# A change to a kernel

A Trainium2 kernel in Tile. Each change is traced through the code before it is run; then its result is given, and at the end why.

## The reference

~~~python
import jax, jax.numpy as jnp
from jax import lax
import numpy as np
D_MODEL = 1024
BATCH = 1
SEQ = 512
DEPTH = 2
CHUNK = 64
N_MIXERS = 2
N_A_LAYERS = (DEPTH + 1) // 2
N_B_LAYERS = DEPTH // 2
SGU_CHUNK = 2 * CHUNK
SGU_HALF = D_MODEL
SGU_GROUPS = 16
SGU_GROUP_DIM = SGU_HALF // SGU_GROUPS
RWKV_HEAD_DIM = 64
RWKV_HEADS = D_MODEL // RWKV_HEAD_DIM
DECAY_LORA = 64
AAA_LORA = 64
GATE_LORA = 160
GN_EPS = 64e-5
N_SHIFT_MIX = 6
FFN_DIM = 2816
CONV_WIDTH = 3
RMS_EPS = 1e-6
kernel_name = "hybrid_sgu_rwkv7_convffn_trunk"
def rms_norm(x, g):
    xf = x.astype(jnp.float32)
    y = xf * lax.rsqrt(jnp.mean(xf * xf, axis=-1, keepdims=True) + RMS_EPS)
    return (y * g.astype(jnp.float32)).astype(x.dtype)
def sgu_mixer(h, w_in, b_in, g_v, w_s, b_s, w_out):
    B, S, _ = h.shape
    z = jax.nn.gelu(h @ w_in + b_in, approximate=False)
    u, v = jnp.split(z, 2, axis=-1)
    v = rms_norm(v, g_v)
    n_blk = S // SGU_CHUNK
    v = v.reshape(B, n_blk, SGU_CHUNK, SGU_GROUPS, SGU_GROUP_DIM)
    causal = jnp.tril(jnp.ones((SGU_CHUNK, SGU_CHUNK), dtype=bool))
    w_causal = jnp.where(causal[None], w_s, 0)
    v = jnp.einsum('gts,bnsgc->bntgc', w_causal, v) + b_s.T[None, None, :, :, None]
    y = u * v.reshape(B, S, SGU_HALF)
    return y @ w_out
def token_shift(x):
    return jnp.pad(x, ((0, 0), (1, 0), (0, 0)))[:, :-1]
def wkv7_scan(r, w, k, v, a, b):
    B, S, H, N = r.shape
    def step(state, inp):
        r_t, w_t, k_t, v_t, a_t, b_t = inp
        sa = jnp.einsum('bhvk,bhk->bhv', state, a_t)
        state = (state * w_t[:, :, None, :]
                 + sa[..., None] * b_t[:, :, None, :]
                 + v_t[..., None] * k_t[:, :, None, :])
        y_t = jnp.einsum('bhvk,bhk->bhv', state, r_t)
        return state, y_t
    xs = tuple(jnp.swapaxes(t, 0, 1) for t in (r, w, k, v, a, b))
    s0 = jnp.zeros((B, H, N, N), jnp.float32)
    _, ys = lax.scan(step, s0, xs)
    return jnp.swapaxes(ys, 0, 1)
def rwkv7_mixer(h, mu, w_r, w_k, w_v, w_o, w0, w1, w2, a0, a1, a2,
                g1, g2, k_k, k_a, r_k, ln_w, ln_b):
    B, S, D = h.shape
    H, N = RWKV_HEADS, RWKV_HEAD_DIM
    f32 = jnp.float32
    xx = token_shift(h) - h
    xr = h + xx * mu[0]
    xw = h + xx * mu[1]
    xk = h + xx * mu[2]
    xv = h + xx * mu[3]
    xa = h + xx * mu[4]
    xg = h + xx * mu[5]
    r = xr @ w_r
    k = xk @ w_k
    v = xv @ w_v
    w = -jax.nn.softplus(-(w0 + jnp.tanh(xw @ w1) @ w2)) - 0.5
    a = jax.nn.sigmoid(a0 + (xa @ a1) @ a2)
    g = jax.nn.sigmoid(xg @ g1) @ g2
    def heads(t):
        return t.reshape(B, S, H, N).astype(f32)
    kk = heads(k * k_k)
    kk = kk * lax.rsqrt(jnp.maximum(jnp.sum(kk * kk, -1, keepdims=True), 1e-24))
    k = k * (1 + (a - 1) * k_a)
    r_h, k_h, v_h, a_h = heads(r), heads(k), heads(v), heads(a)
    decay = jnp.exp(-jnp.exp(heads(w)))
    y = wkv7_scan(r_h, decay, k_h, v_h, -kk, kk * a_h)
    mean = jnp.mean(y, -1, keepdims=True)
    var = jnp.mean(jnp.square(y - mean), -1, keepdims=True)
    y = ((y - mean) * lax.rsqrt(var + GN_EPS)).reshape(B, S, D)
    y = y * ln_w.astype(f32) + ln_b.astype(f32)
    bonus = jnp.sum(r_h * k_h * r_k.astype(f32), -1, keepdims=True) * v_h
    y = (y + bonus.reshape(B, S, D)).astype(h.dtype)
    return (y * g) @ w_o
def conv_ffn(h, w_up, conv_w, conv_b, w_down):
    S = h.shape[1]
    z = h @ w_up
    zp = jnp.pad(z, ((0, 0), (CONV_WIDTH - 1, 0), (0, 0)))
    z = sum(zp[:, j:j + S] * conv_w[j] for j in range(CONV_WIDTH)) + conv_b
    gate, val = jnp.split(z, 2, axis=-1)
    return (jax.nn.silu(gate) * val) @ w_down
def setup_inputs(seed: int = 0) -> dict:
    key = jax.random.key(seed)
    ks = iter(jax.random.split(key, 40))
    f32 = jnp.float32
    def nrm(shape, scale):
        return jax.random.normal(next(ks), shape, f32) * scale
    def gain(shape):
        return 1.0 + 0.05 * jax.random.normal(next(ks), shape, f32)
    D, NA, NB = D_MODEL, N_A_LAYERS, N_B_LAYERS
    H2, F2 = 2 * SGU_HALF, 2 * FFN_DIM
    return {
        "x": nrm((BATCH, SEQ, D), 1.0),
        "norm_mix_g": gain((DEPTH, D)),
        "norm_ffn_g": gain((DEPTH, D)),
        "norm_final_g": gain((D,)),
        "sgu_w_in": nrm((NA, D, H2), D ** -0.5),
        "sgu_b_in": nrm((NA, H2), 0.02),
        "sgu_g_v": gain((NA, SGU_HALF)),
        "sgu_w_s": nrm((NA, SGU_GROUPS, SGU_CHUNK, SGU_CHUNK), 0.5 * SGU_CHUNK ** -0.5),
        "sgu_b_s": gain((NA, SGU_GROUPS, SGU_CHUNK)),
        "sgu_w_out": nrm((NA, SGU_HALF, D), SGU_HALF ** -0.5),
        "rwkv_mu": jax.random.uniform(next(ks), (NB, N_SHIFT_MIX, D), f32),
        "rwkv_w_r": nrm((NB, D, D), D ** -0.5),
        "rwkv_w_k": nrm((NB, D, D), D ** -0.5),
        "rwkv_w_v": nrm((NB, D, D), D ** -0.5),
        "rwkv_w_o": nrm((NB, D, D), D ** -0.5),
        "rwkv_w0": jax.random.uniform(next(ks), (NB, D), f32, minval=-6.0, maxval=-1.0),
        "rwkv_w1": nrm((NB, D, DECAY_LORA), 0.1 * D ** -0.5),
        "rwkv_w2": nrm((NB, DECAY_LORA, D), 0.1 * DECAY_LORA ** -0.5),
        "rwkv_a0": nrm((NB, D), 0.1),
        "rwkv_a1": nrm((NB, D, AAA_LORA), 0.1 * D ** -0.5),
        "rwkv_a2": nrm((NB, AAA_LORA, D), 0.1 * AAA_LORA ** -0.5),
        "rwkv_g1": nrm((NB, D, GATE_LORA), D ** -0.5),
        "rwkv_g2": nrm((NB, GATE_LORA, D), GATE_LORA ** -0.5),
        "rwkv_k_k": 0.85 + 0.05 * jax.random.normal(next(ks), (NB, D), f32),
        "rwkv_k_a": gain((NB, D)),
        "rwkv_r_k": nrm((NB, RWKV_HEADS, RWKV_HEAD_DIM), 0.1),
        "rwkv_ln_w": gain((NB, D)),
        "rwkv_ln_b": nrm((NB, D), 0.02),
        "ffn_w_up": nrm((DEPTH, D, F2), D ** -0.5),
        "ffn_conv_w": nrm((DEPTH, CONV_WIDTH, F2), CONV_WIDTH ** -0.5),
        "ffn_conv_b": nrm((DEPTH, F2), 0.02),
        "ffn_w_down": nrm((DEPTH, FFN_DIM, D), FFN_DIM ** -0.5),
    }
def reference(x, norm_mix_g, norm_ffn_g, norm_final_g,
              sgu_w_in, sgu_b_in, sgu_g_v, sgu_w_s, sgu_b_s, sgu_w_out,
              rwkv_mu, rwkv_w_r, rwkv_w_k, rwkv_w_v, rwkv_w_o,
              rwkv_w0, rwkv_w1, rwkv_w2, rwkv_a0, rwkv_a1, rwkv_a2,
              rwkv_g1, rwkv_g2, rwkv_k_k, rwkv_k_a, rwkv_r_k, rwkv_ln_w, rwkv_ln_b,
              ffn_w_up, ffn_conv_w, ffn_conv_b, ffn_w_down):
    h = x
    for i in range(DEPTH):
        hn = rms_norm(h, norm_mix_g[i])
        j = i // N_MIXERS
        if i % N_MIXERS == 0:
            h = h + sgu_mixer(hn, sgu_w_in[j], sgu_b_in[j], sgu_g_v[j],
                              sgu_w_s[j], sgu_b_s[j], sgu_w_out[j])
        else:
            h = h + rwkv7_mixer(hn, rwkv_mu[j], rwkv_w_r[j], rwkv_w_k[j], rwkv_w_v[j], rwkv_w_o[j],
                                rwkv_w0[j], rwkv_w1[j], rwkv_w2[j],
                                rwkv_a0[j], rwkv_a1[j], rwkv_a2[j],
                                rwkv_g1[j], rwkv_g2[j], rwkv_k_k[j], rwkv_k_a[j], rwkv_r_k[j],
                                rwkv_ln_w[j], rwkv_ln_b[j])
        h = h + conv_ffn(rms_norm(h, norm_ffn_g[i]), ffn_w_up[i], ffn_conv_w[i],
                         ffn_conv_b[i], ffn_w_down[i])
    return rms_norm(h, norm_final_g)
_drawn_inputs = setup_inputs
def setup_inputs(seed=0):
    import zlib
    import numpy as np
    out = dict(_drawn_inputs(seed))
    spreads = {}
    factors = {'sgu_b_in': 3.023,
     'sgu_g_v': 4.26,
     'rwkv_w1': 8.0,
     'rwkv_w2': 8.0,
     'rwkv_a0': 3.486,
     'rwkv_a1': 8.0,
     'rwkv_a2': 8.0,
     'rwkv_ln_w': 2.834,
     'rwkv_ln_b': 8.0,
     'ffn_conv_b': 2.958}
    for name, (base, spread) in spreads.items():
        noise = np.random.default_rng([zlib.crc32(name.encode()), seed]).standard_normal(out[name].shape)
        drawn = base * np.exp(spread * noise) if base else spread * noise
        out[name] = __import__('jax').numpy.asarray(drawn.astype(out[name].dtype))
    for name, factor in factors.items():
        out[name] = (out[name] * factor).astype(out[name].dtype)
    return out
~~~

## The kernel

This version passes the check below. Parts that the changes do not touch are left out, as marked.

~~~python
import math
from contextlib import ExitStack
import numpy as np
import concourse.bacc as bacc
import concourse.bass as bass
import concourse.tile as tile
from concourse import mybir
from concourse.bass_utils import run_bass_kernel_spmd
F32 = mybir.dt.float32
F32R = mybir.dt.float32r
AF = mybir.ActivationFunctionType
ALU = mybir.AluOpType
AX = mybir.AxisListType
PSUM = bass.MemoryType.PSUM
DRAM = bass.MemoryType.DRAM
P = 128
D = 1024
KT = 8
T = 512
NF = 22
C = 64
NCH = T // C
RMS_EPS = 1e-6
GN_EPS = 64e-5
C1 = -0.5 * math.exp(-0.5)
RATES = ((1.0, 6), (1.2, 6, 0.5), (1, 1, 0.8))
BANKS = dict(mm=3, aux=3, e=1, us=1)
PARAMS = [
    ("norm_mix_g", 16), ("norm_ffn_g", 16), ("norm_final_g", 8), ("b_u", 8), ("mu", 48),
    ("w0", 8), ("a0", 8), ("k_k", 8), ("k_a", 8), ("r_k", 8), ("ln_w", 8), ("ln_b", 8),
    ("conv_w", 264), ("conv_b", 88),
]
POFF, _o = {}, 0
for _n, _c in PARAMS:
    POFF[_n] = _o
    _o += _c
NPAR = _o
COFF = dict(ident=0, bones=128, center=256, masks=384, smask=512, causal=768, blk2=896, one=898)
NCST = 899
def constants():
    c = np.zeros((P, NCST), np.float32)
    i = np.arange(P)
    same = (i[:, None] // C) == (i[None, :] // C)
    c[:, 0:128] = np.eye(P)
    c[:, 128:256] = same
    c[:, 256:384] = np.eye(P) - same / C
    s, t = (i % C)[:, None], np.arange(C)[None, :]
    c[:, 384:448] = s < t
    c[:, 448:512] = s <= t
    c[:, 512:768] = (np.arange(256) % C != 0)[None, :]
    c[:, 768:896] = i[:, None] <= i[None, :]
    c[:, 896:898] = (i[:, None] // C) == np.arange(2)[None, :]
    c[:, 898] = 1.0
    return c
def layout(inp):
    f = {k: np.asarray(v) for k, v in inp.items()}
    def cols(a):
        return a.reshape(-1, P).T
    def tile_m(w):
        k, m = w.shape
        return w.reshape(k // P, P, m // P, P).transpose(2, 1, 0, 3).reshape(m // P, P, (k // P) * P)
    def tile_k(w):
        n = w.shape[1] // 512
        return w.reshape(4, 2, P, n, 512).transpose(3, 0, 2, 1, 4).reshape(n, 4, P, 1024)
    a = {}
    a["xT"] = f["x"][0].T.reshape(KT, P, T)
# ... lines 67 to 79 left out
    a["wk"] = tile_m(f["rwkv_w_k"][0])
    a["wo"] = tile_m(f["rwkv_w_o"][0])
    l1 = [f[n][0].reshape(KT, P, 64).transpose(1, 0, 2) for n in ("rwkv_w1", "rwkv_a1")]
    g1 = f["rwkv_g1"][0].reshape(KT, P, 160).transpose(1, 0, 2)
# ... lines 84 to 95 left out
    a["cst"] = constants()
    return {k: np.ascontiguousarray(v) for k, v in a.items()}
class Emit:
    def __init__(self, ctx, tc, A, out):
        self.tc, self.nc, self.A, self.out = tc, tc.nc, A, out
        nc = tc.nc
        self.gp = gp = ctx.enter_context(tc.tile_pool(name="gp", bufs=1))
        self.wp = ctx.enter_context(tc.tile_pool(name="wp", bufs=2))
        self.xr = ctx.enter_context(tc.tile_pool(name="xring", bufs=1))
        self.cst = gp.tile([P, NCST], F32, name="cst")
        self.par = gp.tile([P, NPAR], F32, name="par")
        self.hz = [gp.tile([P, T + 1], F32, name=f"h{k}") for k in range(KT)]
# ... lines 108 to 114 left out
        self.ps = ctx.enter_context(tc.tile_pool(name="ps", bufs=1, space=PSUM))
        self.n = self.turn = 0
        self.x = []
    def c(self, name, w, rows=slice(0, P)):
        return self.cst[rows, COFF[name]:COFF[name] + w]
    def p(self, name, j):
        o = POFF[name] + j
        return self.par[:, o:o + 1]
    def uid(self, s):
        self.n += 1
        return f"{s}_{self.n}"
    def acc(self, tag=None):
        if tag is None:
            self.turn = 1 - self.turn
            tag = ("mm", "aux")[self.turn]
        return self.ps.tile([P, T], F32, tag=tag, bufs=BANKS[tag], name=self.uid(tag))
    def dense_steps(self, acc, w, xs, c0=0, step=2):
        for k in range(0, len(xs), step):
            self.dense(acc, w, xs[k:k + step], first=k == 0, last=k + step >= len(xs), c0=c0 + k * P)
            yield
    def split(self, pool, src, shape, tag, bufs=None, scale=None, rows=None, lo_eng=None):
        nc = self.nc
        hi = pool.tile(shape, F32R, tag=tag + "h", bufs=bufs, name=self.uid(tag + "h"))
        lo = pool.tile(shape, F32R, tag=tag + "l", bufs=bufs, name=self.uid(tag + "l"))
        r = slice(0, P) if rows is None else slice(0, rows)
        n = src.shape[-1]
        if scale is None:
            nc.scalar.copy(hi[r, :n], src)
            (lo_eng or nc.vector).tensor_tensor(lo[r, :n], src, hi[r, :n].bitcast(F32), ALU.subtract)
        else:
            nc.scalar.activation(hi[r, :n], src, AF.Copy, scale=scale)
            nc.vector.scalar_tensor_tensor(lo[r, :n], src, scale, hi[r, :n].bitcast(F32), ALU.mult, ALU.subtract)
        return hi, lo
    def weights(self, src, n=1024, rows=P, part=512):
        w = self.wp.tile([P, 1024], F32, tag="w32", bufs=2, name=self.uid("w32"))
        self.nc.sync.dma_start(w[:rows, :n], src)
        return part, [self.split(self.wp, w[:rows, c:min(c + part, n)], [P, 512], "w", bufs=3, rows=rows)
                      for c in range(0, n, part)]
    @staticmethod
    def wcols(w, c, n, rows=slice(None)):
        part, t = w
        i, o = divmod(c, part)
        return t[i][0][rows, o:o + n], t[i][1][rows, o:o + n]
    def mm3(self, acc, w, x, first, last):
        mm = self.nc.tensor.matmul
        (wh, wl), (xh, xl) = w, x
        mm(acc, wh, xh, start=first, stop=False)
        mm(acc, wh, xl, start=False, stop=False)
        mm(acc, wl, xh, start=False, stop=last)
    def dense(self, acc, w, xs, ncol=P, first=True, last=True, c0=0):
        for k, x in enumerate(xs):
            self.mm3(acc, self.wcols(w, c0 + k * ncol, ncol), x, first and k == 0, last and k == len(xs) - 1)
    def operand(self, src, scale=None, lo_eng=None):
        return self.split(self.xr, src, [P, T], "mx", bufs=10, scale=scale, lo_eng=lo_eng)
    def absorb(self, k, gain):
        nc = self.nc
        if k == 0:
            self.x = []
        if gain is not None:
            self.x.append(self.operand(self.h[k], scale=self.p(*gain[:1], gain[1] + k)))
        if k == 0:
            self.ss = self.gp.tile([P, T], F32, tag="ss", bufs=1, name=self.uid("ss"))
            nc.scalar.activation(self.ss, self.h[k], AF.Square)
        else:
            sq = self.gp.tile([P, T], F32, tag="sq", bufs=2, name=self.uid("sq"))
            nc.scalar.activation(sq, self.h[k], AF.Square)
            (nc.vector if k == KT - 1 else nc.gpsimd).tensor_tensor(self.ss, self.ss, sq, ALU.add)
    def rstd(self):
# ... lines 183 to 186 left out
        r = self.gp.tile([P, 4], F32, tag="rt", bufs=1, name=self.uid("rt"))
# ... lines 188 to 192 left out
        rb = self.gp.tile([P, T], F32, tag="rb", bufs=1, name=self.uid("rb"))
        nc.scalar.copy(rb, z)
        return r, rb
    def rsqrt(self, pool, out, src, scale, eps):
        nc = self.nc
        n = src.shape[-1]
        m = pool.tile([P, n], F32, tag=f"rs{n}", bufs=2, name=self.uid("rs"))
        nc.vector.tensor_scalar(m, src, scale, eps, ALU.mult, ALU.add)
        nc.gpsimd.tensor_tensor(out, m, self.mhalf.to_broadcast([P, n]), ALU.pow)
    def sgu(self, gain):
        nc, tc, A = self.nc, self.tc, self.A
        with ExitStack() as ctx:
            sp = ctx.enter_context(tc.tile_pool(name="sgu", bufs=1))
            x = self.x
            r, rb = self.rstd()
            bvg = sp.tile([P, 2, D], F32, name="bvg")
            nc.sync.dma_start(bvg, A["bvg"].unsqueeze(0).to_broadcast([P, 2, D]))
            bs = sp.tile([P, KT, P], F32, name="bs")
# ... lines 211 to 213 left out
            ws = sp.tile([P, 16, P], F32, name="ws")
# ... lines 215 to 218 left out
            vt = [sp.tile([P, D], F32, name=f"vt{b}") for b in range(4)]
            ssv = sp.tile([P, 2, 4], F32, name="ssv")
            junk = sp.tile([P, 512], F32, name="junk")
# ... lines 222 to 236 left out
            sv = sp.tile([P, 4], F32, name="sv")
            rv = sp.tile([P, 4], F32, name="rv")
# ... lines 239 to 243 left out
            for m in range(KT):
# ... lines 245 to 247 left out
                u = sp.tile([P, T], F32, tag="u", bufs=3, name=self.uid("u"))
# ... lines 249 to 256 left out
                t = sp.tile([P, T], F32, tag="sg", bufs=2, name=self.uid("sg"))
# ... lines 258 to 267 left out
    def ffn(self, l, gain):
        nc, tc, A = self.nc, self.tc, self.A
        with ExitStack() as ctx:
            fp = ctx.enter_context(tc.tile_pool(name=f"ffn{l}", bufs=1))
            x = self.x
            _, rb = self.rstd()
            zs = [fp.tile([P, T + 2], F32, name=f"z{i}") for i in range(4)]
# ... lines 275 to 278 left out
            def cw(j, i):
                return self.p("conv_w", (l * 3 + j) * 44 + i)
            for j in range(NF):
                cv = []
                for i in (j, NF + j):
# ... lines 284 to 289 left out
                    c = fp.tile([P, T], F32, tag="cv", bufs=4, name=self.uid("cv"))
# ... lines 291 to 304 left out
    def final(self, gain):
        nc, tc = self.nc, self.tc
        with ExitStack() as ctx:
            fp = ctx.enter_context(tc.tile_pool(name="fin", bufs=1))
            _, rb = self.rstd()
            for k in range(KT):
                o = fp.tile([P, T], F32, tag="o", bufs=3, name=self.uid("o"))
                nc.vector.scalar_tensor_tensor(o, self.h[k], self.p("norm_final_g", k), rb, ALU.mult, ALU.mult)
                nc.sync.dma_start(self.out[k], o)
    def dump(self, gain):
        for k in range(KT):
            self.nc.sync.dma_start(self.out[k], self.h[k])
    def rwkv(self, gain):
        nc, tc, A = self.nc, self.tc, self.A
        V, S, G = nc.vector, nc.scalar, nc.gpsimd
        with ExitStack() as ctx:
            r = self.r = type("Rwkv", (), {})()
            dp = r.dp = ctx.enter_context(tc.tile_pool(name="rdram", bufs=1, space=DRAM))
            r.hd = [dp.tile([P, T], F32, name=f"hd{p}") for p in range(KT)]
            r.gd = [dp.tile([4, P, T], F32, name=f"gd{g}") for g in range(2)]
            r.std = dp.tile([NCH, P, KT, 2, P], F32, name="std")
            r.lpd = dp.tile([NCH, 2, KT, C, P], F32, name="lpd")
            r.btd = dp.tile([NCH, P, KT, 2, C], F32, name="btd")
            r.vtd = dp.tile([NCH, P, KT, C], F32, name="vtd")
            rp = ctx.enter_context(tc.tile_pool(name="rw", bufs=1))
            dpar = rp.tile([P, 6, KT], F32, name="dpar")
            omu = rp.tile([P, 48], F32, name="omu")
            r.gc = rp.tile([P, KT, NCH], F32, name="gc")
            r.rt = [rp.tile([P, 4, T], F32, name=f"rt{g}") for g in range(2)]
            def pr(name):
                return self.par[:, POFF[name]:POFF[name] + KT]
# ... lines 336 to 343 left out
            xp = ctx.enter_context(tc.tile_pool(name="mix", bufs=1))
            r.lr = [xp.tile([P, T], F32R, name="lrh"), xp.tile([P, T], F32R, name="lrl")]
            def mix(i, k):
                j = i * KT + k
                t = xp.tile([P, T], F32, tag="mt", bufs=2, name=self.uid("mt"))
                S.activation(t, self.hz[k][:, 0:T], AF.Copy, scale=self.p("mu", j))
                V.scalar_tensor_tensor(t, self.h[k], omu[:, j:j + 1], t, ALU.mult, ALU.add)
                return self.operand(t, lo_eng=G)
            r.mix = mix
            with ExitStack() as actx:
                self.rwkv_first(r, omu, actx.enter_context(tc.tile_pool(name="first", bufs=1)))
            self.rwkv_main(r, ctx, gain)
    def rwkv_first(self, r, omu, ep):
        nc, A = self.nc, self.A
        V, S, G = nc.vector, nc.scalar, nc.gpsimd
# ... lines 359 to 361 left out
        def tmp(tag, bufs, w=T):
            return ep.tile([P, w], F32, tag=tag, bufs=bufs, name=self.uid(tag))
        def lowrank(src, n, scales, rows=P):
            w32 = self.wp.tile([P, 1024], F32, tag="w32", bufs=2, name=self.uid("w32"))
            nc.sync.dma_start(w32[:, 0:KT * n], src)
            wk = w32[:, 0:KT * n].rearrange("p (k j c) -> p k j c", k=KT, j=len(scales))
            for j, sc in enumerate(scales):
                V.tensor_tensor(wk[:, :, j], wk[:, :, j], sc.unsqueeze(2).to_broadcast([P, KT, n // len(scales)]), ALU.mult)
            w = 512, [self.split(self.wp, w32[:, c:c + 512], [P, 512], "w", bufs=3) for c in range(0, KT * n, 512)]
            a = self.acc()
            self.dense(a[0:n], w, hx, ncol=n)
            return a[0:n]
        lw = [lowrank(A["l1"], P, [f[:, :, 1], f[:, :, 4]]) for f in (om, mu)]
        _, rb = self.rstd()
        def shifted(now, before, n):
            t, u = tmp("lt", 2), tmp("lu", 2, T + 1)
            G.memset(u[:, 0:1], 0.0)
            V.tensor_tensor(t[0:n], now, rb[0:n], ALU.mult)
            V.tensor_tensor(u[0:n, 1:], before, rb[0:n], ALU.mult)
            G.tensor_tensor(t[0:n], t[0:n], u[0:n, 0:T], ALU.add)
            return t
# ... lines 383 to 422 left out
    def rwkv_main(self, r, ctx, gain):
        nc, tc, A = self.nc, self.tc, self.A
        V, S, G = nc.vector, nc.scalar, nc.gpsimd
        h0, h1 = slice(0, 64), slice(64, 128)
        H = (h0, h1)
        std, lpd, btd, vtd, rt, gc, dq = r.std, r.lpd, r.btd, r.vtd, r.rt, r.gc, r.dq
        U = 4
        W2 = U * C
        ip = ctx.enter_context(tc.tile_pool(name="invert", bufs=1))
        ctx = ctx.enter_context(ExitStack())
        ep = ctx.enter_context(tc.tile_pool(name="pairs", bufs=1))
        def tile_(shape, tag, bufs):
            return ep.tile(shape, F32, tag=tag, bufs=bufs, name=self.uid(tag))
        def tmp(tag, bufs, w=W2):
            return tile_([P, w], tag, bufs)
        def c3(t):
            return t.rearrange("p (c t) -> p c t", t=C)
        def bc(t, n):
            return t.unsqueeze(2).to_broadcast([t.shape[0], t.shape[1], n])
        ks, xk, xv, done, vdone = {}, [], [], set(), set()
        l2 = [ep.tile([P, D], F32R, name=f"l2{t}") for t in "hl"]
        w32 = self.wp.tile([P, 1024], F32, tag="w32", bufs=2, name=self.uid("w32"))
# ... lines 445 to 449 left out
        def keys():
            xk.extend(r.mix(2, k) for k in range(KT))
            for m in range(KT):
                w = self.weights(A["wk"][m])
                a = self.acc("mm")
                yield from self.dense_steps(a, w, xk)
                ks[m] = tmp("key", KT, T)
                S.copy(ks[m], a)
                yield
        def values():
            for j in range(2):
                xv.extend(r.mix(3, k) for k in range(4 * j, 4 * j + 4))
                yield
            for m in range(KT):
                g, i = divmod(m, 4)
                w = self.weights(A["wv"][m])
                a = self.acc("mm")
                yield from self.dense_steps(a, w, xv)
                v = tmp("v", 2, T)
                S.copy(v, a)
                vt = tile_([P, NCH, C], "vt", 2)
                q = self.acc("mm")
                for b in range(4):
                    nc.tensor.matmul(q[:, b * P:(b + 1) * P], v[:, b * P:(b + 1) * P], self.c("center", P),
                                     start=True, stop=True)
                q4 = q.rearrange("p (b h f) -> p b h f", b=4, h=2)
                for hd in range(2):
                    for par in range(2):
                        S.copy(vt[H[1 - hd], par::2, :], q4[H[par], :, hd, :])
                nc.sync.dma_start(vtd[:, :, m].rearrange("c p f -> p c f"), vt)
                while m not in done:
                    yield
                q = self.acc("mm")
                nc.tensor.matmul(q, self.c("bones", P), rt[g][:, i, :], start=True, stop=True)
                b = rt[g][:, i, :]
                V.tensor_tensor(b, q, v, ALU.mult)
                S.activation(b, b, AF.Identity, bias=self.p("ln_b", m))
                vdone.add(m)
                yield
        def decay(p, hf, u):
            cols, ch = slice(hf * W2, (hf + 1) * W2), slice(hf * U, (hf + 1) * U)
            k = ks[p][:, cols]
            th, u.ta = tmp("t1", 3), tmp("t1", 3)
            for j, x in enumerate((th, u.ta)):
                a = self.acc(("e", "us")[j])
                self.mm3(a[:, 0:W2], [t[H[j], p * P:(p + 1) * P] for t in l2], [t[H[j], cols] for t in r.lr], True, True)
                S.activation(x, a[:, 0:W2], AF.Tanh, scale=0.5, bias=dq(j, p))
            u.kn = tmp("t4", 4)
            S.activation(u.kn, k, AF.Copy, scale=dq(2, p))
            V.tensor_scalar(th, th, 1.0, None, ALU.add)
            yield
            cum = tmp("t2", 2)
            V.tensor_tensor_scan(cum, self.c("smask", W2), th, 0.0, ALU.mult, ALU.add)
            u.gt = tile_([P, U, C + 1], "gt", 2)
            G.memset(u.gt[:, :, 0:1], 1.0)
            S.activation(u.gt[:, :, 1:], c3(cum), AF.Exp, scale=C1)
            u.ei = tmp("t3", 2)
            S.activation(u.ei, cum, AF.Exp, scale=-C1)
            V.tensor_copy(gc[:, p, ch], u.gt[:, :, C])
            yield
            sq = tmp("t2", 2)
            S.activation(sq, u.kn, AF.Square)
            q = self.acc("aux")
            for b in range(U // 2):
                nc.tensor.matmul(q[:, 2 * b:2 * b + 2], sq[:, b * P:(b + 1) * P], self.c("blk2", 2),
                                 start=True, stop=True)
            u.n2 = tile_([P, 2, U], "n2", 2)
            G.memset(u.n2, 1.0)
            for hd in range(2):
                for par in range(2):
                    V.tensor_scalar(u.n2[H[hd], hd, par::2], q[H[par], hd:U:2], 1e-24, None, ALU.max)
            V.reciprocal(u.n2, u.n2)
            yield
        def pair(p, hf, u):
            g, i = divmod(p, 4)
            cols, ch = slice(hf * W2, (hf + 1) * W2), slice(hf * U, (hf + 1) * U)
            k, rr = ks[p][:, cols], rt[g][:, i, cols]
            gt, ei, kn, n2 = u.gt, u.ei, u.kn, u.n2
            ar = tile_([P, U, 2, C], "ar", 2)
            G.tensor_tensor(ar[:, :, 0, :], c3(kn), gt[:, :, 0:C], ALU.mult)
            G.tensor_tensor(ar[:, :, 1, :], c3(rr), gt[:, :, 1:], ALU.mult)
            for hd in range(2):
                nc.sync.dma_start(std[ch, H[hd], p, hd, :].rearrange("c p t -> p c t"),
                                  ar[H[hd]].rearrange("p c a t -> p c (a t)"))
            kp = tmp("t4", 4)
            V.tensor_scalar(kp, u.ta, dq(4, p), dq(5, p), ALU.mult, ALU.add)
            G.tensor_tensor(kp, kp, k, ALU.mult)
            bk = tile_([P, U, 3, C], "bk", 2)
            V.scalar_tensor_tensor(u.ta, u.ta, 1.0, ei, ALU.add, ALU.mult)
            V.scalar_tensor_tensor(bk[:, :, 0, :], c3(kn), -0.5, c3(u.ta), ALU.mult, ALU.mult)
            S.copy(bk[:, :, 2, :], bk[:, :, 0, :])
            G.tensor_tensor(bk[:, :, 1, :], c3(kp), c3(ei), ALU.mult)
            V.scalar_tensor_tensor(rr, rr, self.p("r_k", p), kp, ALU.mult, ALU.mult)
            yield
            masks = self.c("masks", P)
            for hd in range(2):
                def bkc(c):
                    return bk[H[hd], c, hd:hd + 2, :].rearrange("p a t -> p (a t)")
                q = self.acc("aux").rearrange("p (c t) -> p c t", t=P)
                for c in range(U):
                    nc.tensor.matmul(q[:, c, :], bkc(c), ar[H[hd], c].rearrange("p a t -> p (a t)"), start=True, stop=True)
                lq = tile_([P, U, P], "lq", 3)
                for c in range(U):
                    V.scalar_tensor_tensor(lq[:, c, :], q[:, c, :], n2[:, hd, c:c + 1], masks, ALU.mult, ALU.mult)
                nc.sync.dma_start(lpd[ch, hd, p].rearrange("c s t -> s c t"), lq[H[hd]])
                nc.sync.dma_start(std[ch, H[1 - hd], p, hd, :].rearrange("c p t -> p c t"), lq[H[1 - hd]])
                yield
            be = tile_([P, U, 3, C], "bk", 2)
            G.tensor_tensor(be.rearrange("p c a t -> p c (a t)"), bk.rearrange("p c a t -> p c (a t)"),
                            bc(gc[:, p, ch], 3 * C), ALU.mult)
            bt = tile_([P, U, 2, C], "bt", 2)
            q = self.acc("aux").rearrange("p (h c t) -> p h c t", h=2, t=C)
            for hd in range(2):
                for c in range(U):
                    nc.tensor.transpose(q[:, hd, c, :], be[H[hd], c, hd:hd + 2, :].rearrange("p a t -> p (a t)"),
                                        self.c("ident", P)[H[hd], H[hd]])
                V.tensor_tensor(bt[:, :, hd, :], q[:, hd], bc(n2[:, hd, :], C), ALU.mult)
            nc.sync.dma_start(btd[ch, :, p].rearrange("c p a t -> p c (a t)"), bt.rearrange("p c a t -> p c (a t)"))
            yield
        def pairs(hf):
            def start(p):
                while p not in ks:
                    next(kg)
                units[p] = type("Unit", (), {})()
                return decay(p, hf, units[p])
            units = {}
            yield from start(0)
            for p in range(KT):
                nxt = start(p + 1) if p + 1 < KT else iter(())
                for _ in pair(p, hf, units[p]):
                    next(nxt, None)
                    yield
                yield from nxt
                if hf == 1:
                    done.add(p)
        def invert(hf):
            ld = lpd[hf * U:(hf + 1) * U].rearrange("c h p s t -> (c h p) s t")
            tn_d = r.dp.tile([64, 32, 32], F32, name=self.uid("tnd"))
            li, tt = ip.tile([P, 32, 32], F32, tag="li", bufs=1, name=self.uid("li")), ip.tile([P, 32, 32], F32, tag="tt", bufs=1, name=self.uid("tt"))
            pr = ip.tile([P, 272], F32, tag="pr", bufs=1, name=self.uid("pr"))
            G.memset(tt, 0.0)
            G.memset(tt.rearrange("p s t -> p (s t)")[:, 0:1024:33], 1.0)
            B = (slice(0, 32), slice(32, 64))
            for b in range(2):
                nc.sync.dma_start(li[H[b]], ld[:, B[b], B[b]])
            yield
            for j in range(31):
                ni, nj = 31 - j, j + 1
                a = li[:, j, j + 1:32].unsqueeze(1).to_broadcast([P, nj, ni])
                b = tt[:, 0:nj, j].unsqueeze(2).to_broadcast([P, nj, ni])
                q = pr[:, 0:ni * nj].rearrange("p (c i) -> p c i", i=ni)
                V.tensor_tensor(q, a, b, ALU.mult)
                V.tensor_tensor(tt[:, 0:nj, j + 1:32], tt[:, 0:nj, j + 1:32], q, ALU.add)
                if j % 4 == 3:
                    yield
            tn = li[h0]
            S.copy(tn, tt[h0].rearrange("p s t -> p t s"))
            nc.sync.dma_start(tn_d, tn)
            for b in range(2):
                nc.sync.dma_start(ld[:, B[b], B[b]], tt[H[b]])
            yield
            m1, m2 = ip.tile([P, 2, 16, 32], F32, tag="m1", bufs=1, name=self.uid("m1")), ip.tile([P, 2, 16, 32], F32, tag="m2", bufs=1, name=self.uid("m2"))
            for q in range(4):
                rows, un = slice(32 * q, 32 * q + 32), slice(16 * q, 16 * q + 16)
                nc.sync.dma_start(m1[rows, 0], ld[un, B[0], B[1]].rearrange("u s t -> s u t"))
                nc.sync.dma_start(m1[rows, 1], tn_d[un].rearrange("u s t -> s u t"))
                nc.sync.dma_start(m2[rows, 0], ld[un, B[1], B[1]].rearrange("u s t -> s u t"))
            yield
            for a, x, y, o in ((m1, m1[:, 0], m1[:, 1], m2[:, 1]), (m2, m2[:, 1], m2[:, 0], m1[:, 0])):
                ps = self.acc("aux").rearrange("p (u t) -> p u t", t=32)
                for u in range(16):
                    for q in range(4):
                        rows = slice(32 * q, 32 * q + 32)
                        nc.tensor.matmul(ps[rows, u, :], x[rows, u, :], y[rows, u, :], start=True, stop=True,
                                         tile_position=(32 * q, 32 * q))
                S.copy(o, ps)
                yield
            for q in range(4):
                rows, un = slice(32 * q, 32 * q + 32), slice(16 * q, 16 * q + 16)
                nc.sync.dma_start(ld[un, B[0], B[1]].rearrange("u s t -> s u t"), m1[rows, 0])
            yield
        chunks, outs = {}, {}
        def load(c):
            st, pt = tile_([P, KT, 2, P], "st", 2), tile_([P, KT, P], "pt", 2)
            bt, vu = tile_([P, KT, 2, C], "cbt", 2), tile_([P, KT, 2, C], "vu", 2)
            nc.sync.dma_start(st, std[c])
            for hd in range(2):
                nc.sync.dma_start(vu[H[1 - hd], :, hd, :], vtd[c, H[1 - hd]])
                nc.sync.dma_start(pt[H[hd]], lpd[c, hd].rearrange("p s t -> s p t"))
                if c == 0:
                    G.memset(vu[H[hd], :, hd, :], 0.0)
            nc.sync.dma_start(bt, btd[c])
            chunks[c] = st, pt, bt, vu
        def scan(g):
            ps = slice(4 * g, 4 * g + 4)
            ih = [(i, 4 * g + i, hd) for i in range(4) for hd in range(2)]
            y = None
            for c in range(NCH):
                last = c == NCH - 1
                if g == 0:
                    if c == 0:
                        load(0)
                    if not last:
                        load(c + 1)
                st, pt, bt, vu = chunks[c]
                if c % 2 == 0:
                    y = tile_([P, 4, 2, C], "y", 4)
                us = self.acc(("us", "mm")[g]).rearrange("p (a i f) -> p a i f", a=2, i=4)
                e = self.acc(("e", "mm")[g]).rearrange("p (a i f) -> p a i f", a=2, i=4)
                for i, p, hd in ih:
                    nc.tensor.matmul(us[H[hd], 0, i, :], st[:, p, hd, 0:C], vu[:, p, hd, :], start=True, stop=True)
                wt = tile_([P, 4, C], "wt", 4)
                V.tensor_copy(wt, us[:, 0])
                if not last:
                    s0 = tile_([P, 4, C], "wt", 4)
                    for hd in range(2):
                        G.tensor_tensor(s0[H[hd]], vu[H[hd], ps, hd, :], bc(gc[H[hd], ps, c], C), ALU.mult)
                yield
                for n, (i, p, hd) in enumerate(ih):
                    nc.tensor.matmul(e[H[hd], 0, i, :], st[:, p, hd, C:P], vu[:, p, hd, :],
                                     start=i == 0, stop=False, skip_group_check=True)
                for i, p, hd in ih:
                    nc.tensor.matmul(us[H[hd], 1, i, :], pt[H[hd], p, 0:C], wt[H[hd], i, :], start=True, stop=True)
                V.tensor_copy(vu[h0, ps, 0, :], us[h0, 1])
                S.copy(vu[h1, ps, 1, :], us[h1, 1])
                yield
                if not last:
                    for i, p, hd in ih:
                        nc.tensor.matmul(us[H[hd], 0, i, :], bt[:, p, hd, :], vu[:, p, hd, :], start=True, stop=True)
                    nvu = chunks[c + 1][3]
                    for hd in range(2):
                        V.tensor_tensor(nvu[H[hd], ps, hd, :], us[H[hd], 0], s0[H[hd]], ALU.add)
                for i, p, hd in ih:
                    nc.tensor.matmul(e[H[hd], 0, i, :], pt[H[hd], p, C:P], vu[H[hd], p, hd, :],
                                     start=False, stop=True, skip_group_check=True)
                for hd in range(2):
                    S.copy(y[H[c % 2], :, hd, :], e[H[hd], 0])
                yield
                if c % 2 == 1:
                    yield from finish(g, c // 2, y)
        def finish(g, b, y):
            y3 = y.rearrange("p i h f -> p (i h) f")
            gb = tile_([P, 4, P], "gb", 2)
            ts = slice(b * P, (b + 1) * P)
            nc.sync.dma_start(gb, r.gd[g][:, :, ts].rearrange("i p t -> p i t"))
            sq = tile_([P, 2 * 4, C], "ysq", 1)
            S.activation(sq, y3, AF.Square)
            ss, rs = tmp("gs", 2, 8), tmp("gr", 2, 8)
            V.tensor_reduce(ss, sq, AX.X, ALU.add)
            self.rsqrt(ep, rs, ss, 1.0 / C, GN_EPS)
            V.tensor_tensor(y3, y3, bc(rs, C), ALU.mult)
            yield
            q = self.acc("aux")
            for i in range(4):
                nc.tensor.transpose(q[:, i * P:(i + 1) * P], y[:, i].rearrange("p h f -> p (h f)"), self.c("ident", P))
            for i in range(4):
                o = rt[g][:, i, ts]
                V.scalar_tensor_tensor(o, q[:, i * P:(i + 1) * P], self.p("ln_w", 4 * g + i), o, ALU.mult, ALU.add)
            G.tensor_tensor(rt[g][:, :, ts], rt[g][:, :, ts], gb, ALU.mult)
            for i in range(4):
                p = 4 * g + i
                if b == 0:
                    outs[p] = [self.xr.tile([P, T], F32R, tag=t, bufs=10, name=self.uid(t)) for t in ("mxh", "mxl")]
                oh, ol = outs[p]
                S.copy(oh[:, ts], rt[g][:, i, ts])
                V.tensor_tensor(ol[:, ts], rt[g][:, i, ts], oh[:, ts].bitcast(F32), ALU.subtract)
            yield
        def chain(*gs):
            for x in gs:
                yield from x
        def lockstep(a, b):
            for _ in a:
                yield
                next(b, None)
                yield
            yield from b
        kg = keys()
        fill = chain(kg, values())
        self.weave(pairs(0), None, fill, *RATES[0])
        self.weave(pairs(1), invert(0), fill, *RATES[1])
        while KT - 1 not in vdone:
            next(fill)
        ctx.close()
        ep = ctx.enter_context(tc.tile_pool(name="scan", bufs=1))
        for k in range(KT):
            nc.sync.dma_start(self.h[k], r.hd[k])
        self.weave(lockstep(scan(0), scan(1)), invert(1), fill, *RATES[2])
        for m in range(KT):
            w = self.weights(A["wo"][m])
            a = self.acc()
            self.dense(a, w, [outs[p] for p in range(KT)])
            V.tensor_tensor(self.h[m], self.h[m], a, ALU.add)
            self.absorb(m, gain)
        ctx.close()
    def weave(self, main, side, fill, rate, lag, side_rate=0.5):
        tc, nc = self.tc, self.nc
        marks, due, side_due = [], 0.0, 0.0
        n0 = len(nc.cur_bb.bb.instructions)
        for _ in main:
            new = nc.cur_bb.bb.instructions[n0:]
            pe = [i for i in new if i.engine == mybir.EngineType.PE]
            marks.extend(pe[-1:] or marks[-1:])
            due += rate
            side_due += side_rate if side else 0
            while side_due >= 1:
                side_due -= 1
                next(side, None)
            while due >= 1:
                due -= 1
                if len(marks) > lag:
                    with tc.issue_after(marks[-1 - lag]):
                        next(fill, None)
                else:
                    next(fill, None)
            n0 = len(nc.cur_bb.bb.instructions)
        for _ in side or ():
            pass
def emit(tc, A, out, phases=("sgu", "ffn0", "rwkv", "ffn1", "final")):
    with ExitStack() as ctx:
        e = Emit(ctx, tc, A, out)
        e.mhalf = e.gp.tile([P, 1], F32, name="mhalf")
        tc.nc.gpsimd.memset(e.mhalf, -0.5)
        gains = dict(sgu=("norm_mix_g", 0), ffn0=("norm_ffn_g", 0), rwkv=("norm_mix_g", KT), ffn1=("norm_ffn_g", KT))
        for k in range(KT):
            e.absorb(k, gains.get(phases[0]))
        for i, ph in enumerate(phases):
            gain = gains.get(phases[i + 1]) if i + 1 < len(phases) else None
            if ph.startswith("ffn"):
                e.ffn(int(ph[3:]), gain)
            else:
                getattr(e, ph)(gain)
def kernel(**inputs):
    arrays = layout(inputs)
    nc = bacc.Bacc("TRN2", target_bir_lowering=False, num_devices=1)
    A = {k: nc.dram_tensor(f"in_{k}", v.shape, mybir.dt.from_np(v.dtype), kind="ExternalInput").ap()
         for k, v in arrays.items()}
    out = nc.dram_tensor("out_yT", (KT, P, T), F32, kind="ExternalOutput").ap()
    with tile.TileContext(nc) as tc:
        emit(tc, A, out)
    r = run_bass_kernel_spmd(nc, [{f"in_{k}": v for k, v in arrays.items()}], core_ids=[0])
    y = np.asarray(r.results[0]["out_yT"])
    return np.ascontiguousarray(y.reshape(D, T).T)[None]
~~~

## The check

Each version is built for the chip and then run in the instruction-level simulator with its race detector on. The run must end, and the outputs must be finite and agree with the reference within bounds. A version can fail by a data race, a semaphore race, a deadlock, NaN or inf, wrong values, a read of memory that it has not written, or a refusal by the build. The simulator fills memory that was never written with NaN and refuses most reads of bytes that still belong to an earlier tile. Tile gives a tile its slot at its first write; tiles of one tag take their slots in the order in which the code first writes them, while other ready work may be reordered; a deadlock over slots is found when the kernel is built.

## Change 1, to the kernel above

~~~diff
--- before.py
+++ after.py
@@ -23,7 +23,9 @@
 RMS_EPS = 1e-6
 GN_EPS = 64e-5
 C1 = -0.5 * math.exp(-0.5)
-RATES = ((1.0, 6), (1.2, 6, 0.5), (1, 1, 0.8))
+RATES = ((1.0, 6), (1.2, 6, 0.5), (1.5, 2, 1.0), (1, 1), (1.0, 2))
+LAG = 4
+VB = 8
 BANKS = dict(mm=3, aux=3, e=1, us=1)
 PARAMS = [
     ("norm_mix_g", 16), ("norm_ffn_g", 16), ("norm_final_g", 8), ("b_u", 8), ("mu", 48),
@@ -629,74 +631,78 @@
                 nc.sync.dma_start(ld[un, B[0], B[1]].rearrange("u s t -> s u t"), m1[rows, 0])
             yield
         chunks, outs = {}, {}
-        def load(c):
-            st, pt = tile_([P, KT, 2, P], "st", 2), tile_([P, KT, P], "pt", 2)
-            bt, vu = tile_([P, KT, 2, C], "cbt", 2), tile_([P, KT, 2, C], "vu", 2)
-            nc.sync.dma_start(st, std[c])
+        def load(g, c):
+            ps = slice(4 * g, 4 * g + 4)
+            st, pt = tile_([P, 4, 2, P], "st", 4), tile_([P, 4, P], "pt", 4)
+            bt, vu = tile_([P, 4, 2, C], "cbt", 4), tile_([P, 4, 2, C], "vu", 4)
+            nc.sync.dma_start(st, std[c][:, ps])
             for hd in range(2):
-                nc.sync.dma_start(vu[H[1 - hd], :, hd, :], vtd[c, H[1 - hd]])
-                nc.sync.dma_start(pt[H[hd]], lpd[c, hd].rearrange("p s t -> s p t"))
+                nc.sync.dma_start(vu[H[1 - hd], :, hd, :], vtd[c, H[1 - hd], ps])
+                nc.sync.dma_start(pt[H[hd]], lpd[c, hd, ps].rearrange("p s t -> s p t"))
                 if c == 0:
                     G.memset(vu[H[hd], :, hd, :], 0.0)
-            nc.sync.dma_start(bt, btd[c])
-            chunks[c] = st, pt, bt, vu
+            nc.sync.dma_start(bt, btd[c][:, ps])
+            chunks[g, c] = st, pt, bt, vu
         def scan(g):
-            ps = slice(4 * g, 4 * g + 4)
-            ih = [(i, 4 * g + i, hd) for i in range(4) for hd in range(2)]
-            y = None
+            ih = [(i, hd) for hd in range(2) for i in range(4)]
+            y, late = None, iter(())
             for c in range(NCH):
                 last = c == NCH - 1
-                if g == 0:
-                    if c == 0:
-                        load(0)
-                    if not last:
-                        load(c + 1)
-                st, pt, bt, vu = chunks[c]
+                if c == 0:
+                    load(g, 0)
+                st, pt, bt, vu = chunks.pop((g, c))
                 if c % 2 == 0:
                     y = tile_([P, 4, 2, C], "y", 4)
                 us = self.acc(("us", "mm")[g]).rearrange("p (a i f) -> p a i f", a=2, i=4)
                 e = self.acc(("e", "mm")[g]).rearrange("p (a i f) -> p a i f", a=2, i=4)
-                for i, p, hd in ih:
-                    nc.tensor.matmul(us[H[hd], 0, i, :], st[:, p, hd, 0:C], vu[:, p, hd, :], start=True, stop=True)
+                for i, hd in ih:
+                    nc.tensor.matmul(us[H[hd], 0, i, :], st[:, i, hd, 0:C], vu[:, i, hd, :], start=True, stop=True)
                 wt = tile_([P, 4, C], "wt", 4)
                 V.tensor_copy(wt, us[:, 0])
                 if not last:
                     s0 = tile_([P, 4, C], "wt", 4)
                     for hd in range(2):
-                        G.tensor_tensor(s0[H[hd]], vu[H[hd], ps, hd, :], bc(gc[H[hd], ps, c], C), ALU.mult)
-                yield
-                for n, (i, p, hd) in enumerate(ih):
-                    nc.tensor.matmul(e[H[hd], 0, i, :], st[:, p, hd, C:P], vu[:, p, hd, :],
+                        G.tensor_tensor(s0[H[hd]], vu[H[hd], :, hd, :], bc(gc[H[hd], 4 * g:4 * g + 4, c], C), ALU.mult)
+                next(late, None)
+                yield
+                for i, hd in ih:
+                    nc.tensor.matmul(us[H[hd], 1, i, :], pt[H[hd], i, 0:C], wt[H[hd], i, :], start=True, stop=True)
+                V.tensor_copy(vu[h0, :, 0, :], us[h0, 1])
+                S.copy(vu[h1, :, 1, :], us[h1, 1])
+                for i, hd in ih:
+                    nc.tensor.matmul(e[H[hd], 0, i, :], st[:, i, hd, C:P], vu[:, i, hd, :],
                                      start=i == 0, stop=False, skip_group_check=True)
-                for i, p, hd in ih:
-                    nc.tensor.matmul(us[H[hd], 1, i, :], pt[H[hd], p, 0:C], wt[H[hd], i, :], start=True, stop=True)
-                V.tensor_copy(vu[h0, ps, 0, :], us[h0, 1])
-                S.copy(vu[h1, ps, 1, :], us[h1, 1])
+                next(late, None)
                 yield
                 if not last:
-                    for i, p, hd in ih:
-                        nc.tensor.matmul(us[H[hd], 0, i, :], bt[:, p, hd, :], vu[:, p, hd, :], start=True, stop=True)
-                    nvu = chunks[c + 1][3]
+                    load(g, c + 1)
+                    for i, hd in ih:
+                        nc.tensor.matmul(us[H[hd], 0, i, :], bt[:, i, hd, :], vu[:, i, hd, :], start=True, stop=True)
+                    nvu = chunks[g, c + 1][3]
                     for hd in range(2):
-                        V.tensor_tensor(nvu[H[hd], ps, hd, :], us[H[hd], 0], s0[H[hd]], ALU.add)
-                for i, p, hd in ih:
-                    nc.tensor.matmul(e[H[hd], 0, i, :], pt[H[hd], p, C:P], vu[H[hd], p, hd, :],
+                        V.tensor_tensor(nvu[H[hd], :, hd, :], us[H[hd], 0], s0[H[hd]], ALU.add)
+                for i, hd in ih:
+                    nc.tensor.matmul(e[H[hd], 0, i, :], pt[H[hd], i, C:P], vu[H[hd], i, hd, :],
                                      start=False, stop=True, skip_group_check=True)
                 for hd in range(2):
                     S.copy(y[H[c % 2], :, hd, :], e[H[hd], 0])
+                next(late, None)
                 yield
                 if c % 2 == 1:
-                    yield from finish(g, c // 2, y)
+                    late = finish(g, c // 2, y)
+            yield from late
         def finish(g, b, y):
             y3 = y.rearrange("p i h f -> p (i h) f")
             gb = tile_([P, 4, P], "gb", 2)
             ts = slice(b * P, (b + 1) * P)
             nc.sync.dma_start(gb, r.gd[g][:, :, ts].rearrange("i p t -> p i t"))
-            sq = tile_([P, 2 * 4, C], "ysq", 1)
+            sq = tile_([P, 2 * 4, C], "ysq", 2)
             S.activation(sq, y3, AF.Square)
+            yield
             ss, rs = tmp("gs", 2, 8), tmp("gr", 2, 8)
             V.tensor_reduce(ss, sq, AX.X, ALU.add)
             self.rsqrt(ep, rs, ss, 1.0 / C, GN_EPS)
+            yield
             V.tensor_tensor(y3, y3, bc(rs, C), ALU.mult)
             yield
             q = self.acc("aux")
@@ -717,29 +723,55 @@
         def chain(*gs):
             for x in gs:
                 yield from x
-        def lockstep(a, b):
-            for _ in a:
+        def project(g):
+            for m in range(KT):
+                w = self.weights(A["wo"][m][:, 512 * g:512 * g + 512], n=512)
+                a = self.acc("mm")
+                yield from self.dense_steps(a, w, [outs[4 * g + i] for i in range(4)])
+                V.tensor_tensor(self.h[m], self.h[m], a, ALU.add)
+                if g == 1:
+                    self.absorb(m, gain)
+        def take(gen, n):
+            for _ in range(n):
+                if next(gen, self) is self:
+                    return
+                yield
+        def lockstep(a, b, n):
+            for _ in range(n):
+                next(a, None)
                 yield
                 next(b, None)
                 yield
-            yield from b
         kg = keys()
         fill = chain(kg, values())
         self.weave(pairs(0), None, fill, *RATES[0])
-        self.weave(pairs(1), invert(0), fill, *RATES[1])
-        while KT - 1 not in vdone:
+        inv = invert(0)
+        self.weave(pairs(1), inv, fill, *RATES[1])
+        for _ in inv:
+            pass
+        while VB - 1 not in vdone:
             next(fill)
-        ctx.close()
-        ep = ctx.enter_context(tc.tile_pool(name="scan", bufs=1))
+        if VB == KT:
+            ctx.close()
+            ep = ctx.enter_context(tc.tile_pool(name="scan", bufs=1))
+        s0, s1, inv = scan(0), scan(1), invert(1)
+        n = 3 * LAG - 1
+        self.weave(take(s0, n), inv, fill, *RATES[2])
+        for _ in inv:
+            pass
+        for _ in fill:
+            pass
         for k in range(KT):
             nc.sync.dma_start(self.h[k], r.hd[k])
-        self.weave(lockstep(scan(0), scan(1)), invert(1), fill, *RATES[2])
-        for m in range(KT):
-            w = self.weights(A["wo"][m])
-            a = self.acc()
-            self.dense(a, w, [outs[p] for p in range(KT)])
-            V.tensor_tensor(self.h[m], self.h[m], a, ALU.add)
-            self.absorb(m, gain)
+        self.weave(lockstep(s0, s1, 3 * (NCH - LAG) + 4), None, iter(()), *RATES[3])
+        for _ in s0:
+            pass
+        p0 = project(0)
+        self.weave(s1, None, p0, *RATES[4])
+        for _ in p0:
+            pass
+        for _ in project(1):
+            pass
         ctx.close()
     def weave(self, main, side, fill, rate, lag, side_rate=0.5):
         tc, nc = self.tc, self.nc
@@ -762,8 +794,6 @@
                 else:
                     next(fill, None)
             n0 = len(nc.cur_bb.bb.instructions)
-        for _ in side or ():
-            pass
 def emit(tc, A, out, phases=("sgu", "ffn0", "rwkv", "ffn1", "final")):
     with ExitStack() as ctx:
         e = Emit(ctx, tc, A, out)
~~~

### Trace

1. The diff, hunk by hunk.
 - `RATES` gains two entries; `LAG = 4`, `VB = 8` are new.
 - `load(g, c)` works per half: tags `st`, `pt`, `cbt`, `vu`, four bufs, 4 pairs instead of 8; key `chunks[g, c]`.
 - `scan`: `ih` becomes `(i, hd)`, hd outer; loading moves to the third segment; the `e` matmuls on `st[..., C:P]` move behind the `us[..., 1]` matmuls and the two copies into `vu`; `finish` becomes `late`, stepped between segments.
 - `finish`: `ysq` bufs 2, two more yields.
 - `project(g)`, `take`, a counted `lockstep`; `wo` is consumed in halves through tag `mm`.
 - The driver: explicit drains of `inv`, later reload of `h`; `weave` no longer drains `side`.

2. Shapes and space in `load`. `st` is 4·2·128·4 = 4096 B, four of them 16 KiB, as two of 8192 B were; `pt`, `cbt`, `vu` likewise keep their totals. `ysq` adds one 2048 B slot. The scan pool sums to about 60 KiB (16+8+8+8+8+4+4+4). The pairs pool closed before it holds at least `key` 16, `l2` 8, `bk` 6, `lq` 6 and 4 each of `v`, `vt`, `t4`, `ar`, `bt`, plus `t1`, `t2`, `t3`, `gt`, about 65 KiB, so the freed space covers it. `lpd[c, hd, ps]` is [4, 64, 128], rearranged to [64, 4, 128], which is `pt[H[hd]]`. `vtd[c, H[1 - hd], ps]` is [64, 4, 64], the shape of `vu[H[1 - hd], :, hd, :]`. The shapes fit.

3. Slots by code order. Does any scan tag need a fifth buffer? In segment 3 of chunk c, `load(g, c + 1)` runs while `pt`, `cbt`, `vu` of chunk c are still to be read: two per scan, four for both. `wt` holds `wt` and `s0`, two per scan, four. `y` of chunk 2 is first written in its segment 3, while `late` for chunk 1 still needs its `y` until segment 1 of chunk 3: two per scan, four. `gb` and `ysq` need one per scan. All counts meet their bufs exactly.

4. PSUM tag `mm`, three banks, in `self.weave(s1, None, p0, ...)`. Live at once: scan 1's `us`, its `e`, and the projection's `a`, whose add comes before the next `a` is written. Three at most. The deadlock suspicion for `mm` closes there.

5. Yield arithmetic. A scan yields 3·8 = 24 times plus 4 from the last `late`, 28 in all. `take(s0, 11)` ends at the second yield of chunk 3. Is `load(0, 4)` traced before `invert(1)` finishes writing `lpd[4:8]`? It sits in segment 3 of chunk 3, the twelfth step, and `for _ in inv: pass` comes before that. Then `lockstep(s0, s1, 16)` brings `s0` to 27 and `for _ in s0` ends it, so `outs[0..3]` are complete before `project(0)`. `s1` stands at 16 and is finished by the weave. `invert(0)` is also drained before chunk 0 is loaded. Order closed.

6. `finish` as `late`. Four parts: square; reduce and `rsqrt`; scale; transposes and outputs. Set after chunk 1, it takes three steps in chunk 2 and the fourth in segment 1 of chunk 3, before chunk 3 replaces `late`. No unfinished `late` is dropped.

7. `project`. `A["wo"][m][:, 512 * g:512 * g + 512]` holds k-tiles 4g to 4g+3, matched with `outs[4 * g + i]`; `wcols` sees columns 0 to 511 of one split tile. `first` holds at k=0 and `last` at k=2. `h[m]` gets both halves and `absorb` runs only for g=1. In tag `mx` (10 slots), `absorb(6)` finds 4 outs and 6 operands live; it needs `dense` of m=7 to go ahead, which depends on nothing of `absorb(6)` and may be reordered before it, being other ready work. Closed.

8. Accumulation flags of `e`. With `ih` hd outer, `start=i == 0` falls on (0,0) and (0,1), the first matmul in each 64-partition half. As the Trainium skill's PSUM page states, a first matmul clears written bits over the bank and the quadrants written, and later ones overwrite where bits are clear. Thus i = 1..3 overwrite their own columns, and the final `start=False` matmuls add. The flags hold.

9. The moved `e` matmuls. What does `vu` hold when they run? By layout, `vu[H[hd], :, hd, :]` is the state: zeroed by `G.memset` at c == 0, later written through `nvu[H[hd], :, hd, :]` as `us + s0`. `vu[H[1 - hd], :, hd, :]` is v from `vtd`. Rows `H[hd]` of `st[..., C:P]` hold `ar[:, :, 1, :]`, which is `rr` times `gt`; the product wanted is r times the incoming state, plus the masked term times v.

10. Old order: `e` from `st[:, p, hd, C:P]` and `vu`, then the `us[..., 1]` matmuls, then `V.tensor_copy(vu[h0, ps, 0, :], us[h0, 1])` and `S.copy(vu[h1, ps, 1, :], us[h1, 1])`. Those copies replace the state by the solved u.
 New order: `us[..., 1]` matmuls, `V.tensor_copy(vu[h0, :, 0, :], us[h0, 1])`, `S.copy(vu[h1, :, 1, :], us[h1, 1])`, and only then `nc.tensor.matmul(e[H[hd], 0, i, :], st[:, i, hd, C:P], vu[:, i, hd, :], ...)`. For hd = 0 the matmul reads `vu[h0, i, 0, :]`, exactly what the vector copy wrote; for hd = 1, `vu[h1, i, 1, :]`, what the scalar copy wrote.

11. Could a second copy of the state, or dependency tracking, save it? `s0` holds the state scaled by `gc`, but only the `nvu` add reads it. Tile derives dependencies from the order in which the code accesses a tile, so the matmul of each hd is made to wait for that hd's copy; it reads u on every schedule and no race arises.

12. Trips by hand. c = 0: the state is zero, so the rows should contribute nothing; now r·u is added. c = 3: r·S of three chunks is missing and r·u stands in its place. c = 7: the same. Afterwards `pt[..., C:P]` times u is added rightly, so `e` = r·u + masked·v + pt·u instead of r·S + masked·v + pt·u. The recurrence stays right, since `us[..., 0]` was read before the copies and `bt` wants u; only the output `y` is wrong, in every chunk and head. The group normalisation rescales `y` but does not remove the error, and `ln_w`, `wo` and the rest carry it into `out`.

13. Weighing. Space, slots, DRAM order, PSUM flags and shapes close. The one fault is certain on every schedule: the incoming state is overwritten before the `e` matmul reads it. All bytes are written and finite, so neither NaN nor a stale read is expected. The forecast is a run that ends with finite outputs far from the reference.

Verdict before the run: it gives wrong values (chance of passing: 3 in 100).

### Result

The version gave wrong values.

~~~text
output 0 (1, 512, 1024): relative error 8.951e-01 (under 2e-2 is asked for); farthest at (0, 141, 857): -2.1891849040985107 for 2.638639211654663
~~~

## Trying a fix

Step 10 found it. The relative error 8.951e-01, with -2.189 for 2.639 at (0, 141, 857), is the finite wrong output it predicts from `e`. The repair must make the `st[:, i, hd, C:P]` matmuls precede both copies into `vu`, keeping `us[..., 1]` first.

~~~diff
--- before.py
+++ after.py
@@ -668,9 +668,9 @@
                 for i, hd in ih:
                     nc.tensor.matmul(us[H[hd], 1, i, :], pt[H[hd], i, 0:C], wt[H[hd], i, :], start=True, stop=True)
-                V.tensor_copy(vu[h0, :, 0, :], us[h0, 1])
-                S.copy(vu[h1, :, 1, :], us[h1, 1])
                 for i, hd in ih:
                     nc.tensor.matmul(e[H[hd], 0, i, :], st[:, i, hd, C:P], vu[:, i, hd, :],
                                      start=i == 0, stop=False, skip_group_check=True)
+                V.tensor_copy(vu[h0, :, 0, :], us[h0, 1])
+                S.copy(vu[h1, :, 1, :], us[h1, 1])
                 next(late, None)
                 yield
~~~

The `e` matmuls now read the incoming state, and both copies into `vu` wait for those reads. No tile, buffer or PSUM bank is added, and `start=i == 0` still opens each half of `e`. The failing run already built and ended, so slots are unlikely to trouble. The remaining risk is a second value fault hidden by this one, in `late`, `load` or `project`; their indices and step counts agree. Chance of passing: 94 in 100.

The patched version passed the check.

The pass confirms that reading the state before the copies mends the values; it was not run on a chip. The patch cures the fault and keeps `us[..., 1]` ahead of `e`. It gives up letting the copies go before the `e` matmuls. "Must ... precede both copies" is too strong: each hd's matmuls need only precede that hd's copy. They could also stand before the `us[..., 1]` matmuls, as before the change. Step 10 names the overwrite; the finite wrong output is derived in steps 12 and 13.

## Why change 1 failed

The deciding rule comes from the code and from Tile: dependencies follow the order in which the code accesses a tile, so a read placed after an in-place overwrite waits for it and takes the new values without a race. Before the change the same rule protected these lines, since the read stood ahead of the overwrite. A chip would compute the same wrong sum, since the order is part of the program (not run).

The trace in hindsight. The forecast was right. Steps 9 and 10 decided it, by naming what `vu[H[hd], :, hd, :]` holds and setting the old order beside the new; step 11 excluded a race. The counts were redone: 24 + 4 = 28 yields, 11 + 16 = 27, four slots each for `pt`, `cbt`, `vu`, `wt`, `y`, and scan tags near 60 KiB. Step 7 closed its `mx` doubt on the reordering of ready work; the patched version keeps those lines, so slots, `mm` banks, `late` and `project` are settled for the check. The verdict did not rest on left-out lines, though the `pairs` total was only a partial sum.

To carry over. When a change moves a read past a write to the same bytes, set down what those bytes hold before and after the write, and which of the two the formula needs.
